# Hybrid attention and retention layer with 32-expert top-4 mixture and gating

A Trainium2 kernel in Tile, and a series of changes to it. Each change is traced through the code, then its result is given.

The kernel runs attention and retention over 512 tokens, adds their projection to the input, routes each token to four of 32 experts, and ends with a gated projection and norms. Weights stream through a rotating set of raw tiles: `prefetch` issues a DMA on SP, and `next_piece` splits the oldest tile into high and low F32R parts for three-term matmuls, while small experts use the raw tile directly through `whole_piece`. For each expert, `up` or `up64` accumulates into PSUM, `act` applies the clamped gate, and `down` or `down64` accumulates into the single `dn` tile. `gated` then scales the result by the routing weight, and `scatter` adds it to `acc` by indirect DMA. Dependency tracking on tiles and slots orders the engines, and `issue_after` adds placement edges on top.

## The inputs

The reference program's inputs, by name, type and shape:

~~~text
x: float32 [1, 512, 1024]
p: float32 [1, 1, 512, 256]
positions: int32 [1, 512]
rel_bias_table: float32 [32, 8]
g_mix_norm: float32 [1, 1024]
w_in: float32 [1, 1024, 2816]
b_in: float32 [1, 2816]
ret_norm_g: float32 [1, 4, 128]
att_sinks: float32 [1, 8]
w_out: float32 [1, 1024, 1024]
g_moe_norm: float32 [1, 1024]
w_router: float32 [1, 1024, 32]
b_router: float32 [1, 32]
w_up: float32 [1, 32, 1024, 2048]
b_up: float32 [1, 32, 2048]
w_down: float32 [1, 32, 1024, 1024]
b_down: float32 [1, 32, 1024]
w_ple_gate: float32 [1, 1024, 1024]
w_ple_proj: float32 [1, 256, 1024]
g_ple_norm: float32 [1, 1024]
g_final: float32 [1024]
~~~

## The kernel

This version passes the check below. Parts that the changes do not touch are left out, as marked.

~~~python
import math
from contextlib import ExitStack, nullcontext
from types import SimpleNamespace
import numpy as np
import concourse.bass as bass
import concourse.tile as tile
from concourse import bass_utils, mybir
from concourse._compat import with_exitstack
F32 = mybir.dt.float32
F32R = mybir.dt.float32r
BF16 = mybir.dt.bfloat16
I32 = mybir.dt.int32
U32 = mybir.dt.uint32
AF = mybir.ActivationFunctionType
ALU = mybir.AluOpType
AX = mybir.AxisListType
PSUM = bass.MemoryType.PSUM
DRAM = bass.MemoryType.DRAM
P = 128
S = 512
NT = S // P
D = 1024
KD = D // P
E = 32
FF = 1024
HR = 4
NEG = -1.0e30
EPS = 1e-5
ALPHA = 1.702
LIMIT = 7.0
S_MAX = float(ALPHA * LIMIT / (1.0 + math.exp(-ALPHA * LIMIT)))
CAP = 96
RAW1, RAW2, RAW3 = 3, 5, 4
FAR = 1000.0
C_ID, C_CAUS, C_IOTA, C_TRI = 0, 128, 256, 384
C_INV, C_KS, C_OS, C_IO32, C_SEL, C_VB, C_BASE = 512, 576, 592, 608, 640, 672, 680
C_SGN, C_HALF, C_EID, C_TOK, C_KEY, C_REV, C_N = 696, 697, 698, 700, 704, 736, 1120
BIG = [c == "L" for c in "LL" + "SLLSL" * 5 + "SLLLS"]
NBIG = sum(BIG)
RANK = [sum(BIG[:t]) if BIG[t] else NBIG + t - sum(BIG[:t]) for t in range(len(BIG))]
CAPS = 64
def _constants():
# ... lines 43 to 68 left out
    c[:, C_SEL:C_SEL + E] = np.tile(np.eye(E), (4, 1))
# ... lines 70 to 81 left out
def hymba_kernel(ctx, tc, x, p, positions, rel_bias_table, g_mix_norm, w_in, b_in, ret_norm_g,
# ... lines 83 to 90 left out
    dram = ctx.enter_context(tc.tile_pool(name="dram", bufs=1, space=DRAM))
    acc = dram.tile([S, D], F32, name="acc")
    xg = dram.tile([S, D], F32, name="xg")
    rev_d = dram.tile([P, 8, 384], F32, name="rev_d")
    slot_d = [dram.tile([CAP * E, 2], F32, name=f"slot_d{k}") for k in range(4)]
    pos_d = dram.tile([E, P, NT], F32, name="pos_d")
    gate_d = dram.tile([E, P, NT], F32, name="gate_d")
    def pool(stack, name, bufs=1, space=None, side=None):
        kw = {}
        if space is not None:
            kw["space"] = space
        if side is not None:
            kw["side"] = side
        return stack.enter_context(tc.tile_pool(name=name, bufs=bufs, reuse_waits="tile", **kw))
# ... lines 105 to 109 left out
    cst = const.tile([P, C_REV], F32, name="cst")
    nc.scalar.dma_start(out=cst[:, 0:P], in_=consts[:, 0:P])
    ident = cst[:, C_ID:C_ID + P]
    R = SimpleNamespace(eid={})
    free = [rawp] * RAW1
    def raw_tile(dt=F32):
        pl_ = free.pop(0)
        return pl_.tile([P, 2048], dt, name="raw"), pl_
    def split(raw, parts=None, dst=None):
        if dst is None:
            wh = whp.tile([P, 2048], F32R, name="wh")
            wl = wlp.tile([P, 2048], F32R, name="wl")
        else:
            wh, wl = dst
        if parts is None:
            parts = [(lambda t: t, lambda t: t)]
        for src, to in parts:
            R.split_act = nc.scalar.activation(to(wh), src(raw), AF.Copy)
            R.split_dve = nc.vector.tensor_tensor(out=to(wl), in0=src(raw), in1=to(wh).bitcast(F32), op=ALU.subtract)
        return wh, wl
    def w_half(w, k0, c0):
        def load(t):
            nc.sync.dma_start(out=t.rearrange("p (k c) -> p k c", k=4),
                              in_=w[k0 * P:(k0 + 4) * P, c0:c0 + 512].rearrange("(k p) c -> p k c", p=P))
        return load
    def w_kv(t):
        nc.sync.dma_start(out=t.rearrange("p (k c) -> p k c", k=8),
                          in_=w_in[:, 2560:2816].rearrange("(k p) c -> p k c", p=P))
    def w_ret(h, k0):
        def load(t):
            tv = t.rearrange("p (k s c) -> p k s c", k=4, s=4)
            src = w_in[k0 * P:(k0 + 4) * P, :].rearrange("(k p) c -> p k c", p=P)
            for s in range(4):
                c0 = s * 512 + h * P
                nc.sync.dma_start(out=tv[:, :, s, :], in_=src[:, :, c0:c0 + P])
        return load
    def expert_of(w, t):
        if t < 2:
            return w[t]
        if t not in R.eid:
            r = RANK[t]
            with tc.issue_after(R.load.ins):
                R.eid[t] = nc.values_load(R.eid_i[0:1, r:r + 1], engines=[mybir.EngineType.SP], min_val=0,
                                          max_val=E - 1)
        return w[bass.ds(R.eid[t], 1)].rearrange("o k c -> (o k) c")
    def w_up_piece(e, k):
        def load(t):
            R.load = nc.sync.dma_start(out=t, in_=expert_of(w_up, e)[k * P:(k + 1) * P, :])
        return load
    def w_down_piece(e, f):
        def load(t):
            src = expert_of(w_down, e)[f * 2 * P:(f + 1) * 2 * P, :].rearrange("(k p) c -> p k c", p=P)
            R.load = nc.sync.dma_start(out=t.rearrange("p (k c) -> p k c", k=2), in_=src)
        return load
    def w_proj_piece(t):
        nc.sync.dma_start(out=t.rearrange("p (k c) -> p k c", k=2),
                          in_=w_ple_proj.rearrange("(k p) c -> p k c", p=P))
    pieces = [w_ret(0, 0), w_ret(0, 4), w_kv, w_half(w_in, 0, 2048), w_half(w_in, 4, 2048)]
# ... lines 168 to 182 left out
    state = {"next": 0, "limit": n_first}
    def prefetch(after=None):
        if free and state["next"] < min(len(pieces), state["limit"]):
            t, pl_ = raw_tile()
            if after is not None:
                nc.scalar.activation(t[:, 0:1], after[:, 0:1], AF.Copy)
            pieces[state["next"]](t)
            queue.append((t, pl_))
            state["next"] += 1
    def next_piece(parts=None, dst=None, more=True):
        t, pl_ = queue.pop(0)
        r = split(t, parts, dst)
        free.append(pl_)
        if more:
            prefetch()
        return r
    def whole_piece(use):
        t, pl_ = queue.pop(0)
        use(t)
        free.append(pl_)
        prefetch()
    def bcast(pl_, src, n, name, eng=None, bufs=1):
        t = pl_.tile([P, n], F32, name=name, bufs=bufs)
        (eng or nc.gpsimd).dma_start(out=t, in_=src.rearrange("(o n) -> o n", o=1).broadcast_to([P, n]))
        return t
    def rstd(ss, n, width, mul=None, table=False):
        v = small.tile([P, width], F32, name=f"rs_v{width}")
        y = small.tile([P, width], F32, name=f"rs_y{width}")
        t = small.tile([P, width], F32, name=f"rs_t{width}")
# ... lines 212 to 220 left out
        def vyy():
            if width == 1:
                nc.vector.scalar_tensor_tensor(t, in0=y, scalar=v, in1=y, op0=ALU.mult, op1=ALU.mult)
            else:
                nc.vector.tensor_tensor(out=t, in0=y, in1=y, op=ALU.mult)
                nc.vector.tensor_tensor(out=t, in0=t, in1=v, op=ALU.mult)
# ... lines 227 to 229 left out
        if not table:
            vyy()
            w = small.tile([P, width], F32, name=f"rs_w{width}")
# ... lines 233 to 238 left out
    def sumsq(src, junk):
        ss = small.tile([P, 1], F32, name="ss")
        nc.scalar.activation(junk, src, AF.Square, accum_out=ss)
        return ss
    def split_ps(t, hi, lo):
        nc.scalar.activation(hi, t, AF.Copy)
        return nc.vector.tensor_tensor(out=lo, in0=t, in1=hi.bitcast(F32), op=ALU.subtract)
    def split_t(tp, src, hi, lo, n=KD):
        for g in range(0, n, 4):
            m = min(4, n - g)
            t = tp.tile([P, 4, P], F32, name="tp")
            for j in range(m):
                nc.tensor.transpose(out=t[:, j, :], in_=src[:, (g + j) * P:(g + j + 1) * P], identity=ident)
            ins = split_ps(t[:, 0:m, :], hi[:, g:g + m, :], lo[:, g:g + m, :])
        return ins
    def mm3(o, lhs, rhs, first, last):
        (ah, al), (bh, bl) = lhs, rhs
        nc.tensor.matmul(o, lhsT=ah, rhs=bh, start=first, stop=False)
        nc.tensor.matmul(o, lhsT=al, rhs=bh, start=False, stop=False)
        nc.tensor.matmul(o, lhsT=ah, rhs=bl, start=False, stop=last)
    def mm4(o, lhs, rhs, first, last):
        for a, b in ((0, 0), (1, 0), (0, 1)):
            for k in range(4):
                nc.tensor.matmul(o, lhsT=lhs(k)[a], rhs=rhs(k)[b], start=(first and (a, b, k) == (0, 0, 0)),
                                 stop=(last and (a, b, k) == (0, 1, 3)))
    def kslice(w, k):
        return w[:, k * 512:(k + 1) * 512]
    def flat(t):
        return t.rearrange("p a b -> p (a b)")
# ... lines 268 to 270 left out
    mix = [raw3.tile([P, 2048], F32R, name="raw").rearrange("p (a k t) -> a p k t", a=2, k=KD) for _ in range(NT)]
# ... lines 272 to 278 left out
    xh = actp.tile([P, KD, S], F32R, name="act_h")
    xl = actp.tile([P, KD, S], F32R, name="act_l")
    bias_c = const.tile([P, 16], F32, name="bias_c")
    pos_i = const.tile([P, NT], I32, name="pos_i")
    nx = ExitStack()
    n1 = pool(nx, "n1", 2)
    xts = [n1.tile([P, D], F32, name="xt", bufs=NT) for _ in range(NT)]
# ... lines 286 to 292 left out
    warm = small.tile([P, 1], F32, name="warm", bufs=1)
# ... lines 294 to 298 left out
    for i in range(NT):
        r = rstd(sumsq(xts[i], n1.tile([P, D], F32, name="xn")), D, 1, table=True)
        xn = n1.tile([P, D], F32, name="xn")
# ... lines 302 to 309 left out
    cos = rot.tile([P, NT, 64], F32, name="cos")
    sin = rot.tile([P, NT, 64], F32, name="sin")
    nsin = rot.tile([P, NT, 64], F32, name="nsin")
    band = at.tile([P, 8, 256], F32, name="band")
    akT = at.tile([P, S], F32, name="akT")
    av = at.tile([P, NT, P], F32, name="av")
    aqT = at.tile([P, 4, S], F32, name="aqT")
    rng_b = rp.tile([P, 512], F32, name="rng_b", bufs=1)
    nc.gpsimd.dma_start(out=rng_b, in_=ret_norm_g.rearrange("o h d -> o (h d)").broadcast_to([P, 512]))
    def side_tables():
        rev_c = at2.tile([P, 512], F32, name="s_sb")[:, 0:384]
        nc.scalar.dma_start(out=rev_c, in_=consts[:, C_REV:C_N])
        tab = at2.tile([P, 512], F32, name="pT")[:, 0:P]
        nc.vector.memset(tab, 0.0)
        nc.vector.memset(tab[32:33, :], 1.0)
        tab8 = small.tile([32, 8, 1], F32, name="tab8", bufs=1)
        nc.gpsimd.dma_start(out=tab8, in_=rel_bias_table.rearrange("b (h o) -> b h o", o=1))
        nc.vector.tensor_copy(out=tab[0:32, :].rearrange("p (h r) -> p h r", r=16), in_=tab8.broadcast_to([32, 8, 16]))
        vec = at2.tile([P, 512], F32, name="pT")[:, 0:P]
# ... lines 329 to 333 left out
        t = tp.tile([P, 4, P], F32, name="tp")
        nc.tensor.transpose(out=t[:, 0, :], in_=vec, identity=ident)
        nc.vector.tensor_copy(out=bias_c, in_=t[:, 0, 0:16])
        t = tp.tile([P, 4, P], F32, name="tp")
        nc.tensor.matmul(t[:, 0:3, :], lhsT=tab, rhs=rev_c, start=True, stop=True)
        rev = at2.tile([P, 512], F32, name="s_sb")[:, 0:384]
# ... lines 340 to 343 left out
    def attention_in():
        wh, wl = next_piece()
        wkv = [w.rearrange("p (k c) -> p k c", k=8) for w in (wh, wl)]
        avT = at2.tile([P, S], F32, name="s_sb")
        for dst, c0, bcol in ((akT, 0, 4), (avT, P, 5)):
            ps = mm.tile([P, 512], F32, name="mm")
# ... lines 350 to 352 left out
        t = tp.tile([P, 4, P], F32, name="tp")
# ... lines 354 to 362 left out
        for j in range(4):
            ps = mm.tile([P, 512], F32, name="mm")
# ... lines 365 to 368 left out
    def rotary_tables():
        pos_f = small.tile([P, NT], F32, name="pos_f", bufs=1)
        nc.vector.tensor_copy(out=pos_f, in_=pos_i)
        ang = rp.tile([P, 2, 256], F32, name="qkT").rearrange("p a b -> p (a b)")[:, 0:256].rearrange("p (i d) -> p i d", i=NT)
# ... lines 373 to 379 left out
        for dst, shift in ((sin, 0.0), (cos, 0.25)):
            nrot = rp.tile([P, 2, P], F32, name="y").rearrange("p a (b d) -> p (a b) d", d=64)
# ... lines 382 to 397 left out
    def attention(nb):
        nk = 1 if nb == 0 else 2
        k0 = max(nb - 1, 0) * P
        o_sb = at2.tile([P, 512], F32, name="o_sb", bufs=1)
        for kv in range(2):
            rows = slice(kv * 64, kv * 64 + 64)
            o_ps = oap.tile([P, 4, P], F32, name="o_ps")
            sm = small.tile([P, 4], F32, name="sm")
            mx = small.tile([P, 4], F32, name="mx")
            nmx = small.tile([P, 4], F32, name="nmx")
            for gp in range(2):
                h0 = kv * 4 + gp * 2
                g2 = slice(gp * 2, gp * 2 + 2)
                s_ps = sps.tile([P, 512], F32, name="s_ps").rearrange("p (a b) -> p a b", a=2)
# ... lines 412 to 414 left out
                s_sb = at2.tile([P, S], F32, name="s_sb").rearrange("p (a b) -> p a b", a=2)
# ... lines 416 to 425 left out
                t = tp.tile([P, 4, P], F32, name="tp")
# ... lines 427 to 429 left out
                pT = at2.tile([P, 512], F32, name="pT").rearrange("p (a b) -> p a b", a=4)
# ... lines 431 to 435 left out
            es = small.tile([P, 4], F32, name="es")
# ... lines 437 to 448 left out
    def retention(h):
        bias = rp.tile([P, 4, P], F32, name="bias", bufs=1)
# ... lines 451 to 454 left out
        for grp in range(2):
            i0 = grp * 2
            u = rp.tile([P, 2, 512], F32, name="u")
            for ii in range(2):
                tok = slice((i0 + ii) * P, (i0 + ii + 1) * P)
                ps = mm.tile([P, 512], F32, name="mm")
# ... lines 461 to 464 left out
            ra = rp.tile([P, 2, 256], F32, name="ra")
            rb = rp.tile([P, 2, 256], F32, name="rb", bufs=1)
# ... lines 467 to 477 left out
            t = tp.tile([P, 4, P], F32, name="tp")
# ... lines 479 to 481 left out
            qkT = rp.tile([P, 2, 256], F32, name="qkT")
            nc.scalar.activation(flat(qkT), flat(t), AF.Copy)
            vs = rp.tile([P, 2, P], F32, name="vs")
            nc.gpsimd.tensor_tensor(out=vs, in0=u[:, :, 256:384], in1=ks[:, i2, h:h + 1].broadcast_to([P, 2, P]),
                                    op=ALU.mult)
            gt = rp.tile([P, 2, P], F32, name="gt")
# ... lines 488 to 491 left out
            o_ps = orp.tile([P, 4, P], F32, name="or_ps")
            for ii in range(2):
                n = i0 + ii
                cs = slice(ii * P, (ii + 1) * P)
                s_ps = sps.tile([P, 512], F32, name="s_ps")
                nc.tensor.matmul(s_ps[:, 0:P], lhsT=qkT[:, 1, cs], rhs=qkT[:, 0, cs], start=True, stop=True)
                sc = rp.tile([P, P], F32, name="sc")
# ... lines 499 to 502 left out
                if n < NT - 1:
                    st = sps.tile([P, 512], F32, name="s_ps")
                    nc.tensor.matmul(st[:, 0:P], lhsT=ra[:, ii, P:2 * P], rhs=vs[:, ii, :], start=True, stop=True)
                    r_new = rp.tile([P, P], F32, name="r_prev")
# ... lines 507 to 511 left out
            ss = small.tile([P, 2], F32, name="ss2")
            for ii in range(2):
                junk = rp.tile([P, P], F32, name="junk", bufs=1)
# ... lines 515 to 517 left out
            y = rp.tile([P, 2, P], F32, name="y")
# ... lines 519 to 521 left out
            t = tp.tile([P, 4, P], F32, name="tp")
# ... lines 523 to 546 left out
    R.bias = rt.tile([P, 1536], F32R, name="bias")
    sv = b_raw[:, 0:1024].rearrange("p (c t) -> p c t", t=2)[:, :, 1]
    nc.gpsimd.tensor_scalar(sv, sv, 1.0, None, op0=ALU.add)
    b_hi = whp.tile([P, 2048], F32R, name="wh")
# ... lines 551 to 555 left out
    state["limit"] = n_moe
    while free:
        prefetch()
    free.append(b_pool)
    prefetch()
    ident_b = const.tile([P, P], BF16, name="ident_b")
    tri_b = const.tile([P, P], BF16, name="tri_b")
    ones_b = const.tile([P, P], BF16, name="ones_b")
    base_b = const.tile([P, 6], BF16, name="base_b")
    nc.gpsimd.tensor_copy(out=ident_b, in_=ident)
    nc.gpsimd.tensor_copy(out=tri_b, in_=cst[:, C_TRI:C_TRI + P])
    nc.gpsimd.memset(ones_b, 1.0)
    nc.gpsimd.tensor_copy(out=base_b, in_=cst[:, C_BASE:C_BASE + 6])
    sel = const.tile([P, E], F32R, name="sel")
    nc.scalar.activation(sel[:, 0:2], cst[:, C_SEL:C_SEL + 2], AF.Copy)
    same = const.tile([P, P], F32, name="same")
    nc.gpsimd.memset(same, 0.0)
    for v in range(2):
        nc.gpsimd.memset(same[v * 64:v * 64 + 64, v * 64:v * 64 + 64], 1.0)
    iota = cst[:, C_IOTA:C_IOTA + P]
    io32 = cst[:, C_IO32:C_IO32 + E]
    vb = cst[:, C_VB:C_VB + 8].rearrange("p (i c) -> p i c", c=2)
    posm = rt.tile([P, NT, E], F32, name="posm")
    gates = rt.tile([P, NT, E], F32, name="gates")
    cap_r = rt.tile([P, E], F32, name="cap_r")
    R.eid_i = rt.tile([P, E], I32, name="eid_i")
    msk_b = rt.tile([P, NT, E], BF16, name="msk_b")
    v_all = rt.tile([P, NT, 2, 6], BF16, name="v_all")
    pay = rt.tile([P, NT, 4, 2], F32, name="pay")
    slots = rt.tile([P, E, 2], F32, name="slots")
    slot_i = rt.tile([P, E], I32, name="slot_i")
    nblk = rt.tile([P, E], I32, name="nblk")
    xe = [rt.tile([P, D], F32, name=f"xe{j}") for j in range(2)]
# ... lines 589 to 591 left out
    def fill_v(v, pos_neg, gate, r0, r1, eng):
        eng.tensor_copy(out=v[..., 3], in_=gate)
        eng.tensor_tensor(out=r0, in0=gate, in1=v[..., 3], op=ALU.subtract)
        eng.tensor_copy(out=v[..., 4], in_=r0)
        eng.tensor_tensor(out=r1, in0=r0, in1=v[..., 4], op=ALU.subtract)
        eng.tensor_copy(out=v[..., 5], in_=r1)
    tl = pool(px, "tl", 2, side="right")
    h1 = tl.tile([P, NT, D], F32, name="h1", bufs=1)
    for i in range(NT):
        nc.gpsimd.dma_start(out=h1[:, i, :], in_=x_v[:, i, :])
    g_moe = xe[1]
    nc.gpsimd.dma_start(out=g_moe, in_=g_moe_norm[0].rearrange("(o n) -> o n", o=1).broadcast_to([P, D]))
    b_rt = bcast(tl, b_router[0], E, "b_rt")
    wr = tl.tile([P, KD, E], F32, name="wr", bufs=1)
    nc.gpsimd.dma_start(out=wr, in_=w_router.rearrange("(k p) e -> p k e", p=P))
    nc.gpsimd.tensor_tensor(out=wr, in0=wr, in1=bias_c[:, 6:14].rearrange("p (k o) -> p k o", o=1).broadcast_to([P, KD, E]),
                            op=ALU.mult)
    for c in range(2):
        nc.gpsimd.tensor_copy(out=v_all[:, :, :, c], in_=vb[:, :, c:c + 1].broadcast_to([P, NT, 2]))
    oh_all = tl.tile([P, NT, 4, E], F32, name="oh_all", bufs=1)
    nc.gpsimd.memset(slots, 0.0)
    for k in range(4):
        nc.gpsimd.tensor_copy(out=pay[:, :, k, 0], in_=cst[:, C_TOK:C_TOK + NT])
    def route_tile(i, logits):
        top_v = small.tile([P, 8], F32, name="top_v")
        top_i = small.tile([P, 8], U32, name="top_i")
        top_f = small.tile([P, 4], F32, name="top_f")
        nv = small.tile([P, 1], F32, name="nv")
        gk = small.tile([P, 4], F32, name="gk")
        gs = small.tile([P, 1], F32, name="gs")
        nc.vector.max(out=top_v, in_=logits)
        nc.vector.max_index(out=top_i, in_max=top_v, in_values=logits)
        nc.vector.tensor_copy(out=top_f, in_=top_i[:, 0:4])
        oh = oh_all[:, i]
        nc.vector.tensor_tensor(out=oh, in0=io32.rearrange("p (o e) -> p o e", o=1).broadcast_to([P, 4, E]),
                                in1=top_f.rearrange("p (k o) -> p k o", o=1).broadcast_to([P, 4, E]), op=ALU.is_equal)
        msk = tl.tile([P, E], F32, name="msk")
        nc.vector.tensor_reduce(out=msk, in_=oh.rearrange("p k e -> p e k"), op=ALU.add, axis=AX.X)
        nc.vector.tensor_copy(out=msk_b[:, i, :], in_=msk)
        nc.gpsimd.tensor_scalar(nv, top_v[:, 0:1], -1.0, None, op0=ALU.mult)
        nc.scalar.activation(gk, top_v[:, 0:4], AF.Exp, bias=nv, accum_out=gs)
        nc.vector.reciprocal(out=gs, in_=gs)
        nc.vector.tensor_scalar(gk, gk, gs, None, op0=ALU.mult)
        nc.gpsimd.tensor_copy(out=pay[:, i, :, 1], in_=gk)
        t = tp.tile([P, 4, P], F32, name="tp")
        o = t[:, 0, 0:E]
        for j in range(i):
            nc.tensor.matmul(o, lhsT=ones_b, rhs=msk_b[:, j, :], start=(j == 0), stop=False)
        nc.tensor.matmul(o, lhsT=tri_b, rhs=msk_b[:, i, :], start=(i == 0), stop=True)
        nc.vector.scalar_tensor_tensor(posm[:, i, :], in0=msk, scalar=-FAR, in1=o, op0=ALU.mult, op1=ALU.add)
        nc.vector.tensor_scalar(v_all[:, i, 0:2, 2], o[:, 0:2], -1.0, None, op0=ALU.mult)
        og = tl.tile([P, 4, E], F32, name="og", bufs=1)
        nc.gpsimd.tensor_tensor(out=og, in0=oh, in1=gk.rearrange("p (k o) -> p k o", o=1).broadcast_to([P, 4, E]), op=ALU.mult)
        nc.vector.tensor_reduce(out=gates[:, i, :], in_=og.rearrange("p k e -> p e k"), op=ALU.add, axis=AX.X)
        fill_v(v_all[:, i, 0:2], None, gates[:, i, 0:2], tl.tile([P, 2], F32, name="r0"), tl.tile([P, 2], F32, name="r1"),
               nc.gpsimd)
    lg = tl.tile([P, NT, E], F32, name="lg", bufs=1)
    hs = [[None, None] for _ in range(NT)]
    for c in range(2):
        cs = slice(c * 512, (c + 1) * 512)
        ws = {1: next_piece(), 0: next_piece()}
        for i in range(NT):
            tok = slice(i * P, (i + 1) * P)
            ps = mm.tile([P, 512], F32, name="mm") if i % 2 == 0 else sps.tile([P, 512], F32, name="s_ps")
            order = [4, 5, 6, 7, 0, 1, 2, 3]
            for k in order:
                mm3(ps, (mix[i][0][:, k, :], mix[i][1][:, k, :]), [kslice(w, k % 4) for w in ws[k // 4]],
                    k == order[0], k == order[-1])
            if c == 1:
                free.append(raw3)
                prefetch()
            nc.vector.tensor_tensor(out=h1[:, i, cs], in0=ps, in1=h1[:, i, cs], op=ALU.add)
            t = tp.tile([P, 4, P], F32, name="tp")
            for j in range(4):
                k = c * 4 + j
                nc.tensor.transpose(out=t[:, j, :], in_=h1[:, i, k * P:(k + 1) * P], identity=ident)
            hs[i][c] = small.tile([P, 1], F32, name="hs", bufs=8)
            ht = tl.tile([P, 4, P], F32, name="hT")
            nc.scalar.activation(flat(ht), h1[:, i, cs], AF.Square, scale=1.0 / 32.0, accum_out=hs[i][c])
            nc.scalar.activation(ht, t, AF.Copy)
            o = oap.tile([P, 4, P], F32, name="o_ps")[:, 0, 0:E]
# ... lines 673 to 676 left out
            else:
                nc.vector.tensor_tensor(out=lg[:, i, :], in0=o, in1=lg[:, i, :], op=ALU.add)
                xn = tl.tile([P, D], F32, name="xn")
                for cc in range(2):
                    cs = slice(cc * 512, (cc + 1) * 512)
                    nc.gpsimd.tensor_tensor(out=xn[:, cs], in0=h1[:, i, cs], in1=g_moe[:, cs], op=ALU.mult)
                r = rstd(hs[i], None, 1)
                R.last_act = nc.scalar.activation(xn, xn, AF.Copy, scale=r)
                logits = tl.tile([P, E], F32, name="logits")
                nc.vector.scalar_tensor_tensor(logits, in0=lg[:, i, :], scalar=r, in1=b_rt, op0=ALU.mult, op1=ALU.add)
                nc.sync.dma_start(out=xg[tok, :], in_=xn)
                nc.sync.dma_start(out=acc[tok, :], in_=h1[:, i, :])
                route_tile(i, logits)
    def route(posm_ap, v_ap):
        sm = R.sa.tile([P, NT, P], BF16, name="slot_m")
        nc.vector.tensor_tensor(out=sm, in0=iota.rearrange("p (o s) -> p o s", o=1).broadcast_to([P, NT, P]),
                                in1=posm_ap.broadcast_to([P, NT, P]), op=ALU.is_equal)
        t = R.tp.tile([P, 4, P], F32, name="tp")
        idx = small.tile([P, 1], I32, name="idx", bufs=4)
        ig = small.tile([P, 2], F32, name="ig", bufs=4)
        for c in range(2):
            o = t[:, 0, c * 3:c * 3 + 3]
            nc.tensor.matmul(o, lhsT=ident_b, rhs=base_b[:, c * 3:c * 3 + 3], start=True, stop=False)
            for i in range(NT):
                nc.tensor.matmul(o, lhsT=sm[:, i, :], rhs=v_ap[:, i, c * 3:c * 3 + 3], start=False, stop=(i == NT - 1))
            nc.vector.tensor_reduce(out=ig[:, c:c + 1], in_=o, op=ALU.add, axis=AX.X)
            if c == 0:
                R.last = nc.vector.tensor_copy(out=idx, in_=ig[:, 0:1])
        return idx, ig[:, 1:2]
    def gather(idx, dst, n, h=1):
        return nc.gpsimd.indirect_dma_start(out=dst[0:n, 0:D // h], out_offset=None,
                                     in_=xg.rearrange("s (h d) -> (s h) d", h=h),
                                     in_offset=bass.IndirectOffsetOnAxis(ap=idx[0:n, :], axis=0),
                                     bounds_check=S * h - 1, oob_is_err=False)
    def prep(src):
        h, l = R.sa.tile([P, KD, P], F32R, name="xTh", bufs=1), R.sa.tile([P, KD, P], F32R, name="xTl", bufs=1)
        R.prep = split_t(R.tp, src, h, l)
        return h, l
    def transposed64(src, dst, scale=1.0):
        t = R.tp.tile([P, 4, P], F32, name="tp")
        for j in range(4):
            nc.tensor.transpose(out=t[:, j, :], in_=src[:, j * P:(j + 1) * P], identity=ident)
        nc.scalar.activation(dst.rearrange("p (v j) s -> p j v s", v=2), t.rearrange("p j (v s) -> p j v s", v=2), AF.Copy,
                             scale=scale)
        return dst
    def prep64(src):
        h = R.sa.tile([P, KD, P], F32R, name="xTh", bufs=1).bitcast(F32)[:, 0:4, :]
        return transposed64(src, h.rearrange("p j (v s) -> p (j v) s", v=2))
    def act_t64(a):
        return transposed64(a, R.sb.tile([P, KD, 64], F32, name="aT64", bufs=1), 1.0 / ALPHA)
    def add_bias(o, e, c0, n, **kw):
        for c in range(0, n, 512):
            for v in range(2):
                rows = slice(v * 64, v * 64 + 64)
                m = nc.tensor.matmul(o[v][:, c:c + 512], lhsT=sel[rows, RANK[e]:RANK[e] + 1].broadcast_to([64, P]),
                                     rhs=R.bias[rows, c0 + c:c0 + c + 512], **kw)
        return m
    def up_tile():
        return R.up.tile([P, 1024], F32, name="up")
    def up(xT, piece, e):
        h = [up_tile(), up_tile()]
        for k in range(KD):
            wh, wl = piece(k)
            for a, w in ((xT[0], wh), (xT[1], wh), (xT[0], wl)):
                for n in range(4):
                    nc.tensor.matmul(h[n // 2][:, n % 2 * 512:n % 2 * 512 + 512], lhsT=a[:, k, :],
                                     rhs=w[:, n * 512:(n + 1) * 512], start=(k == 0 and a is xT[0] and w is wh), stop=False)
        R.up_end = add_bias(h, e, 0, 1024, start=False, stop=True)
        return h
    def bias64(o, e, c0):
        s2 = R.sa.tile([P, P], F32R, name="sel2")
        nc.scalar.activation(s2, same, AF.Copy, scale=sel[:, RANK[e]:RANK[e] + 1].bitcast(F32))
        for c in range(0, o.shape[1], 512):
            nc.tensor.matmul(o[:, c:c + 512], lhsT=s2, rhs=R.bias[:, c0 + c:c0 + c + 512], start=True, stop=False)
    def pairs64(o, xT, k, w, last):
        n = w.shape[1] // 2
        for c in range(0, n, 512):
            for v in range(2):
                R.pair = nc.tensor.matmul(o[v * 64:v * 64 + 64, c:c + 512], lhsT=xT[:, k, :],
                                          rhs=w[:, v * n + c:v * n + c + 512], start=False, stop=last, tile_position=(0, v * 64))
    def up64(xT, e):
        h = up_tile()
        bias64(h, e, 0)
        for k in range(KD):
            whole_piece(lambda w: pairs64(h, xT, k, w, k == KD - 1))
        R.up_end = R.pair
        return [h]
    def down64(aT, e):
        o = R.dn.tile([P, D], F32, name="dn")[:, 0:512]
        with tc.issue_after(R.up_end.ins):
            bias64(o, e, 1024)
        for f in range(4):
            def use(w):
                for kk in range(2):
                    pairs64(o, aT, f * 2 + kk, w[:, kk * D:(kk + 1) * D], f * 2 + kk == KD - 1)
            whole_piece(use)
        return o
    def act(h):
        sg = R.sb.tile([P, FF], F32, name="sg", bufs=1)
        a = R.sb.tile([P, FF], F32, name="a", bufs=1)
        for v, h_ in enumerate(h):
            hv = h_.rearrange("p (c t) -> p c t", t=2)
            cs = slice(v * 512, (v + 1) * 512)
            nc.scalar.activation(sg[:, cs], hv[:, :, 0], AF.Silu, scale=ALPHA)
            nc.vector.tensor_scalar(a[:, cs], hv[:, :, 1], LIMIT + 1.0, 1.0 - LIMIT, op0=ALU.min, op1=ALU.max)
            R.act = nc.vector.scalar_tensor_tensor(a[:, cs], in0=sg[:, cs], scalar=S_MAX, in1=a[:, cs], op0=ALU.min,
                                                   op1=ALU.mult)
        return a
    def halves(t, n):
        return [v.rearrange("p (k s) -> p k s", k=n) for v in t.rearrange("p (a s) -> a p s", a=2)]
    def act_t(a, dst=None):
        h, l = dst or [R.sb.tile([P, KD, P], F32R, name=n, bufs=1) for n in ("aTh", "aTl")]
        for g in range(2):
            t = R.tp.tile([P, 4, P], F32, name="tp")
            for j in range(4):
                k = g * 4 + j
                nc.tensor.transpose(out=t[:, j, :], in_=a[:, k * P:(k + 1) * P], identity=ident)
            g4 = slice(g * 4, g * 4 + 4)
            nc.scalar.activation(h[:, g4, :], t, AF.Copy, scale=1.0 / ALPHA)
            nc.vector.scalar_tensor_tensor(flat(l[:, g4, :]), in0=flat(t), scalar=1.0 / ALPHA,
                                           in1=flat(h[:, g4, :]).bitcast(F32), op0=ALU.mult, op1=ALU.subtract)
        return h, l
    def down(aT, piece, e):
        o = R.dn.tile([P, D], F32, name="dn")
        with tc.issue_after(R.up_end.ins):
            add_bias([o[:, 0:512], o[:, 512:D]], e, 1024, 512, start=True, stop=False)
        for f in range(4):
            wh, wl = piece(f)
            for kk in range(2):
                k = f * 2 + kk
                for a, w in ((aT[0], wh), (aT[1], wh), (aT[0], wl)):
                    for n in range(2):
                        nc.tensor.matmul(o[:, n * 512:(n + 1) * 512], lhsT=a[:, k, :],
                                         rhs=w[:, kk * 1024 + n * 512:kk * 1024 + (n + 1) * 512],
                                         start=False, stop=(k == KD - 1 and w is wl))
        return o
    def gated(o, gate):
        y = R.sb.tile([P, D], F32, name="y")
        nc.scalar.activation(y[:, 0:o.shape[1]], o, AF.Copy, scale=gate)
        return y
    def scatter(y, idx, n, h=1):
        nc.gpsimd.indirect_dma_start(out=acc.rearrange("s (h d) -> (s h) d", h=h),
                                     out_offset=bass.IndirectOffsetOnAxis(ap=idx[0:n, :], axis=0),
                                     in_=y[0:n, 0:D // h], in_offset=None, bounds_check=S * h - 1, oob_is_err=False,
                                     compute_op=ALU.add)
    R.sa, R.sb, R.tp = tl, tl, tp
    routes = {}
    def static_gather(e):
        if e < 2:
            routes[e] = route(posm[:, :, e:e + 1], v_all[:, :, e, :])
        else:
            r = RANK[e]
            routes[e] = slot_i[:, r:r + 1], slots[:, r, 1:2]
        R.last_pool = gather(routes[e][0], xe[e % 2], CAP if BIG[e] else P, 1 if BIG[e] else 2)
    static_gather(0)
    static_gather(1)
    t = tp.tile([P, 4, P], F32, name="tp")
# ... lines 834 to 836 left out
    key = tl.tile([P, E], F32, name="key", bufs=1)
    nc.vector.scalar_tensor_tensor(key, in0=o, scalar=float(E), in1=cst[:, C_KEY:C_KEY + E], op0=ALU.mult, op1=ALU.add)
    cmp = tl.tile([P, E], F32, name="cmp", bufs=1)
    kc = small.tile([P, 2], F32, name="kc", bufs=1)
    nc.vector.tensor_tensor(out=cmp, in0=key, in1=cst[:, C_SEL:C_SEL + E], op=ALU.mult)
    nc.vector.tensor_reduce(out=kc[:, 0:1], in_=cmp, op=ALU.add, axis=AX.X)
    lt = tl.tile([P, E], BF16, name="lt", bufs=1)
    nc.vector.tensor_scalar(lt, key, kc[:, 0:1], None, op0=ALU.is_lt)
    rank4 = t[:, 2, 0:E]
    nc.tensor.matmul(rank4, lhsT=ones_b, rhs=lt, start=True, stop=True)
    nc.vector.tensor_scalar(cmp, key, kc[:, 0:1], None, op0=ALU.is_gt)
    nc.vector.tensor_reduce(out=kc[:, 1:2], in_=cmp, op=ALU.add, axis=AX.X)
    perm = tl.tile([P, E], F32, name="perm", bufs=1)
    nc.vector.tensor_scalar(perm, io32, kc[:, 1:2], None, op0=ALU.is_equal)
    u = t[:, 1, 0:E]
    nc.tensor.matmul(u, lhsT=cst[:, C_EID:C_EID + 1].broadcast_to([P, P]), rhs=perm, start=True, stop=True)
    base_r = tl.tile([P, 1, E], F32, name="base_r", bufs=1)
    nc.vector.tensor_scalar(base_r[:, 0, :], rank4, 0.25, FAR * E, op0=ALU.mult, op1=ALU.add)
    val = tl.tile([P, NT, E], F32, name="val", bufs=1)
    nc.vector.scalar_tensor_tensor(val, in0=posm, scalar=float(E), in1=base_r.broadcast_to([P, NT, E]), op0=ALU.mult,
                                   op1=ALU.add)
    nc.vector.tensor_tensor(out=oh_all, in0=oh_all, in1=val.rearrange("p i (k e) -> p i k e", k=1).broadcast_to([P, NT, 4, E]),
                            op=ALU.mult)
    dest_f = small.tile([P, NT * 4], F32, name="dest_f", bufs=1)
    nc.vector.tensor_reduce(out=dest_f, in_=oh_all.rearrange("p i k e -> p (i k) e"), op=ALU.add, axis=AX.X)
    dest = small.tile([P, NT * 4], I32, name="dest", bufs=1)
    nc.vector.tensor_copy(out=dest, in_=dest_f)
# ... lines 864 to 872 left out
    more = tl.tile([P, E], F32, name="cmp", bufs=1)
    nc.vector.tensor_tensor(out=more, in0=o, in1=cap_r, op=ALU.subtract)
    nb_f = tl.tile([P, NT, E], F32, name="nb_f", bufs=1)
    for j in range(NT):
        nc.vector.tensor_scalar(nb_f[:, j, :], more, float(j * P), None, op0=ALU.is_gt)
    nb_s = tl.tile([P, E], F32, name="msk")
    nc.vector.tensor_reduce(out=nb_s, in_=nb_f.rearrange("p j e -> p e j"), op=ALU.add, axis=AX.X)
    nc.vector.tensor_copy(out=nblk, in_=nb_s)
    nb_m = small.tile([P, 1], F32, name="nb_m", bufs=1)
    nc.vector.tensor_reduce(out=nb_m, in_=nb_s, op=ALU.max, axis=AX.X)
    any_blk = rt.tile([P, 1], I32, name="any_blk")
    nc.vector.tensor_copy(out=any_blk, in_=nb_m)
    def read_slots():
        tab = R.sb.tile([P, D], F32, name="y")[:, 0:8 * E].rearrange("p (k f) -> p k f", k=4)
        half = R.sb.tile([P, D], F32, name="y")[:, NBIG:E]
        for k in range(4):
            nc.gpsimd.dma_start(out=tab[0:CAP, k, :], in_=slot_d[k].rearrange("(s e) c -> s (e c)", e=E))
        with tc.issue_after(R.act.ins):
            nc.vector.tensor_reduce(out=slots.rearrange("p e c -> p (e c)")[0:CAP], in_=tab[0:CAP].rearrange("p k f -> p f k"),
                                    op=ALU.add, axis=AX.X)
        nc.gpsimd.dma_start(out=slots[64:P, NBIG:E, :], in_=slots[0:64, NBIG:E, :])
        nc.vector.tensor_scalar(slot_i[0:CAP, 0:NBIG], slots[0:CAP, 0:NBIG, 0], 512.0, None, op0=ALU.add)
        nc.vector.tensor_scalar(half, slots[:, NBIG:E, 0], 2.0, 1024.0, op0=ALU.mult, op1=ALU.add)
        nc.vector.tensor_scalar(slot_i[:, NBIG:E], half, cst[:, C_HALF:C_HALF + 1], None, op0=ALU.add)
    px.close()
    def open_pools(stack, tag, dn=True):
        R.sa = pool(stack, f"{tag}_sa", 2)
        R.sb = pool(stack, f"{tag}_sb", 2)
        R.up = pool(stack, f"{tag}_up", 2, PSUM)
        if dn:
            R.dn = pool(stack, f"{tag}_dn", 1, PSUM)
        R.tp = pool(stack, f"{tag}_tp", 2, PSUM)
    mx = ctx.enter_context(ExitStack())
    open_pools(mx, "moe")
    with tc.issue_after(R.last.ins), tc.issue_after(R.last_act.ins):
        ahead = [next_piece() for _ in range(2)]
        with tc.issue_after(R.split_dve.ins):
            xT = prep(xe[0])
        nc.scalar.activation(warm, warm, AF.Silu)
    with tc.issue_after(R.prep.ins):
        ahead.append(next_piece())
    aT = None
    for e in range(E + 1):
        if e < E:
            def piece(k, e=e):
                if ahead:
                    return ahead.pop(0)
                with tc.issue_after(R.act.ins) if (e, k) == (1, 2) else nullcontext():
                    return next_piece()
            if 0 < e < E - 2:
                static_gather(e + 2)
            h = up(xT, piece, e) if BIG[e] else up64(xT, e)
            a = act(h)
            if e == 0:
                read_slots()
                static_gather(2)
            if e + 1 < E:
                xT = (prep if BIG[e + 1] else prep64)(xe[(e + 1) % 2])
        if e == E - 1:
            last = raw_tile()
            aT_last = act_t64(a)
        if e == E:
            tmp = raw_tile()
            p_sb = tmp[0][:, 0:D].rearrange("p (i d) -> p i d", i=NT)
            nc.sync.dma_start(out=p_sb, in_=p.rearrange("(i p) d -> p i d", p=P))
# ... lines 938 to 953 left out
    w_pr, *ws = [next_piece(more=False) for _ in range(3)]
    def project(ps, js):
        for j in js:
            for c in range(2):
                tok = slice(j * P, (j + 1) * P)
                for k in range(2):
                    mm3(ps[:, (j - js[0]) * D + c * 512:(j - js[0]) * D + (c + 1) * 512], (ph[:, k, tok], pl[:, k, tok]),
                        [w[:, k * D + c * 512:k * D + (c + 1) * 512] for w in w_pr], k == 0, k == 1)
        for j in js:
            nc.scalar.activation(proj[j], ps[:, (j - js[0]) * D:(j - js[0] + 1) * D], AF.Copy)
    project(R.dn.tile([P, D], F32, name="dn"), (0,))
# ... lines 965 to 970 left out
    with tc.If(any_v > 0), ExitStack() as sx:
# ... lines 972 to 978 left out
        pe = ov.tile([P, NT], F32, name="pe")
        ge = ov.tile([P, NT], F32, name="ge")
        with tc.For_i(0, E, 1) as ev:
# ... lines 982 to 985 left out
            with tc.For_i(0, n_e, 1):
                nc.vector.tensor_scalar(pe, pe, -float(P), None, op0=ALU.add)
                v = ov.tile([P, NT, 6], BF16, name="v")
# ... lines 989 to 991 left out
                fill_v(v, None, ge, ov.tile([P, NT], F32, name="r0"), ov.tile([P, NT], F32, name="r1"), nc.vector)
                idx, gate = route(pe.rearrange("p (i o) -> p i o", o=1), v)
                xd = R.sb.tile([P, D], F32, name="y")
                nc.gpsimd.memset(xd, 0.0)
                gather(idx, xd, P)
                xTd = prep(xd)
                def product(o, lhs, w, b, plus, c0=0):
                    for n in range(o.shape[1] // 512):
                        os = slice(n * 512, (n + 1) * 512)
# ... lines 1001 to 1033 left out
    def transposed(i):
        hT[i] = ep2.tile([P, KD, P], F32R, name="hh"), ep2.tile([P, KD, P], F32R, name="hl")
        split_t(tp, h2[i], *hT[i])
    def gate(i, c, parts=1):
        n = 512 // parts
        for j in range(parts):
            cs = slice(c * 512 + j * n, c * 512 + (j + 1) * n)
            ps = mm.tile([P, 512], F32, name="mm", bufs=4)[:, 0:n]
# ... lines 1042 to 1044 left out
            sig = ep2.tile([P, 512], F32, name="sig")[:, 0:n]
# ... lines 1046 to 1048 left out
            ss = small.tile([P, 1], F32, name="ss_e", bufs=8)
# ... lines 1050 to 1052 left out
    def finish(i):
# ... lines 1054 to 1059 left out
        for c in range(2):
            cs = slice(c * 512, (c + 1) * 512)
            ss.append(small.tile([P, 1], F32, name="ss_f", bufs=4))
# ... lines 1063 to 1067 left out
        for c in range(2):
            cs = slice(c * 512, (c + 1) * 512)
            o = ep2.tile([P, 512], F32, name="o", bufs=4)
# ... lines 1071 to 1076 left out
    project(mm.tile([P, D], F32, name="dn"), (3,))
# ... lines 1078 to 1090 left out
_INS = ['x', 'p', 'positions', 'rel_bias_table', 'g_mix_norm', 'w_in', 'b_in', 'ret_norm_g', 'att_sinks', 'w_out',
        'g_moe_norm', 'w_router', 'b_router', 'w_up', 'b_up', 'w_down', 'b_down', 'w_ple_gate', 'w_ple_proj',
        'g_ple_norm', 'g_final']
_OUTS = [((1, 512, 1024), 'float32')]
def kernel(**inputs):
# ... lines 1096 to 1102 left out
    for name, a in [(n, inputs[n]) for n in _INS] + [("consts", _constants())]:
        a = _np.ascontiguousarray(a)
        arrays[f"in_{name}_dram"] = a
        args.append(nc.dram_tensor(f"in_{name}_dram", a.shape, _mybir.dt.from_np(a.dtype), kind="ExternalInput").ap())
    for i, (shape, dtype) in enumerate(_OUTS):
        dt = _mybir.dt.from_np(_np.dtype(dtype))
        args.append(nc.dram_tensor(f"out_{i}_dram", shape, dt, kind="ExternalOutput").ap())
# ... lines 1110 to 1114 left out
~~~

## The check

Each version is built for the chip and then run in the instruction-level simulator with its race detector on. The run must end, and the outputs must be finite and agree with the reference within bounds. A version can fail by a data race (a PSUM bank conflict among them), a semaphore race, a deadlock, NaN or inf, wrong values, a read of memory that it has not written, or a refusal by the build. The simulator fills memory that was never written with NaN and refuses most reads of bytes that still belong to an earlier tile. Tile gives a tile its slot at its first write; tiles of one tag take their slots in the order in which the code first writes them, while other ready work may be reordered; a deadlock over slots is found when the kernel is built.

## Change 1, to the kernel above

~~~diff
--- before.py
+++ after.py
@@ -148,18 +148,16 @@
             return w[t]
         if t not in R.eid:
             r = RANK[t]
-            with tc.issue_after(R.load.ins):
-                R.eid[t] = nc.values_load(R.eid_i[0:1, r:r + 1], engines=[mybir.EngineType.SP], min_val=0,
-                                          max_val=E - 1)
+            R.eid[t] = nc.values_load(R.eid_i[0:1, r:r + 1], engines=[mybir.EngineType.SP], min_val=0, max_val=E - 1)
         return w[bass.ds(R.eid[t], 1)].rearrange("o k c -> (o k) c")
     def w_up_piece(e, k):
         def load(t):
-            R.load = nc.sync.dma_start(out=t, in_=expert_of(w_up, e)[k * P:(k + 1) * P, :])
+            nc.sync.dma_start(out=t, in_=expert_of(w_up, e)[k * P:(k + 1) * P, :])
         return load
     def w_down_piece(e, f):
         def load(t):
-            src = expert_of(w_down, e)[f * 2 * P:(f + 1) * 2 * P, :].rearrange("(k p) c -> p k c", p=P)
-            R.load = nc.sync.dma_start(out=t.rearrange("p (k c) -> p k c", k=2), in_=src)
+            nc.sync.dma_start(out=t.rearrange("p (k c) -> p k c", k=2),
+                              in_=expert_of(w_down, e)[f * 2 * P:(f + 1) * 2 * P, :].rearrange("(k p) c -> p k c", p=P))
         return load
     def w_proj_piece(t):
         nc.sync.dma_start(out=t.rearrange("p (k c) -> p k c", k=2),
@@ -609,7 +607,6 @@
     for c in range(2):
         nc.gpsimd.tensor_copy(out=v_all[:, :, :, c], in_=vb[:, :, c:c + 1].broadcast_to([P, NT, 2]))
     oh_all = tl.tile([P, NT, 4, E], F32, name="oh_all", bufs=1)
-    nc.gpsimd.memset(slots, 0.0)
     for k in range(4):
         nc.gpsimd.tensor_copy(out=pay[:, :, k, 0], in_=cst[:, C_TOK:C_TOK + NT])
     def route_tile(i, logits):
@@ -728,9 +725,8 @@
         for c in range(0, n, 512):
             for v in range(2):
                 rows = slice(v * 64, v * 64 + 64)
-                m = nc.tensor.matmul(o[v][:, c:c + 512], lhsT=sel[rows, RANK[e]:RANK[e] + 1].broadcast_to([64, P]),
-                                     rhs=R.bias[rows, c0 + c:c0 + c + 512], **kw)
-        return m
+                nc.tensor.matmul(o[v][:, c:c + 512], lhsT=sel[rows, RANK[e]:RANK[e] + 1].broadcast_to([64, P]),
+                                 rhs=R.bias[rows, c0 + c:c0 + c + 512], **kw)
     def up_tile():
         return R.up.tile([P, 1024], F32, name="up")
     def up(xT, piece, e):
@@ -741,7 +737,7 @@
                 for n in range(4):
                     nc.tensor.matmul(h[n // 2][:, n % 2 * 512:n % 2 * 512 + 512], lhsT=a[:, k, :],
                                      rhs=w[:, n * 512:(n + 1) * 512], start=(k == 0 and a is xT[0] and w is wh), stop=False)
-        R.up_end = add_bias(h, e, 0, 1024, start=False, stop=True)
+        add_bias(h, e, 0, 1024, start=False, stop=True)
         return h
     def bias64(o, e, c0):
         s2 = R.sa.tile([P, P], F32R, name="sel2")
@@ -752,19 +748,17 @@
         n = w.shape[1] // 2
         for c in range(0, n, 512):
             for v in range(2):
-                R.pair = nc.tensor.matmul(o[v * 64:v * 64 + 64, c:c + 512], lhsT=xT[:, k, :],
-                                          rhs=w[:, v * n + c:v * n + c + 512], start=False, stop=last, tile_position=(0, v * 64))
+                nc.tensor.matmul(o[v * 64:v * 64 + 64, c:c + 512], lhsT=xT[:, k, :], rhs=w[:, v * n + c:v * n + c + 512],
+                                 start=False, stop=last, tile_position=(0, v * 64))
     def up64(xT, e):
         h = up_tile()
         bias64(h, e, 0)
         for k in range(KD):
             whole_piece(lambda w: pairs64(h, xT, k, w, k == KD - 1))
-        R.up_end = R.pair
         return [h]
     def down64(aT, e):
         o = R.dn.tile([P, D], F32, name="dn")[:, 0:512]
-        with tc.issue_after(R.up_end.ins):
-            bias64(o, e, 1024)
+        bias64(o, e, 1024)
         for f in range(4):
             def use(w):
                 for kk in range(2):
@@ -798,8 +792,7 @@
         return h, l
     def down(aT, piece, e):
         o = R.dn.tile([P, D], F32, name="dn")
-        with tc.issue_after(R.up_end.ins):
-            add_bias([o[:, 0:512], o[:, 512:D]], e, 1024, 512, start=True, stop=False)
+        add_bias([o[:, 0:512], o[:, 512:D]], e, 1024, 512, start=True, stop=False)
         for f in range(4):
             wh, wl = piece(f)
             for kk in range(2):
@@ -882,18 +875,16 @@
     nc.vector.tensor_reduce(out=nb_m, in_=nb_s, op=ALU.max, axis=AX.X)
     any_blk = rt.tile([P, 1], I32, name="any_blk")
     nc.vector.tensor_copy(out=any_blk, in_=nb_m)
-    def read_slots():
-        tab = R.sb.tile([P, D], F32, name="y")[:, 0:8 * E].rearrange("p (k f) -> p k f", k=4)
-        half = R.sb.tile([P, D], F32, name="y")[:, NBIG:E]
-        for k in range(4):
-            nc.gpsimd.dma_start(out=tab[0:CAP, k, :], in_=slot_d[k].rearrange("(s e) c -> s (e c)", e=E))
-        with tc.issue_after(R.act.ins):
-            nc.vector.tensor_reduce(out=slots.rearrange("p e c -> p (e c)")[0:CAP], in_=tab[0:CAP].rearrange("p k f -> p f k"),
-                                    op=ALU.add, axis=AX.X)
-        nc.gpsimd.dma_start(out=slots[64:P, NBIG:E, :], in_=slots[0:64, NBIG:E, :])
-        nc.vector.tensor_scalar(slot_i[0:CAP, 0:NBIG], slots[0:CAP, 0:NBIG, 0], 512.0, None, op0=ALU.add)
-        nc.vector.tensor_scalar(half, slots[:, NBIG:E, 0], 2.0, 1024.0, op0=ALU.mult, op1=ALU.add)
-        nc.vector.tensor_scalar(slot_i[:, NBIG:E], half, cst[:, C_HALF:C_HALF + 1], None, op0=ALU.add)
+    tab = tl.tile([P, 4, 2 * E], F32, name="tab", bufs=1)
+    for k in range(4):
+        nc.gpsimd.dma_start(out=tab[0:CAP, k, :], in_=slot_d[k].rearrange("(s e) c -> s (e c)", e=E))
+    R.slots = nc.vector.tensor_reduce(out=slots.rearrange("p e c -> p (e c)")[0:CAP], in_=tab[0:CAP].rearrange("p k f -> p f k"),
+                                      op=ALU.add, axis=AX.X)
+    nc.gpsimd.dma_start(out=slots[64:P, NBIG:E, :], in_=slots[0:64, NBIG:E, :])
+    nc.vector.tensor_scalar(slot_i[0:CAP, 0:NBIG], slots[0:CAP, 0:NBIG, 0], 512.0, None, op0=ALU.add)
+    half = tl.tile([P, E], F32, name="cmp", bufs=1)[:, NBIG:E]
+    nc.vector.tensor_scalar(half, slots[:, NBIG:E, 0], 2.0, 1024.0, op0=ALU.mult, op1=ALU.add)
+    nc.vector.tensor_scalar(slot_i[:, NBIG:E], half, cst[:, C_HALF:C_HALF + 1], None, op0=ALU.add)
     px.close()
     def open_pools(stack, tag, dn=True):
         R.sa = pool(stack, f"{tag}_sa", 2)
@@ -919,13 +910,10 @@
                     return ahead.pop(0)
                 with tc.issue_after(R.act.ins) if (e, k) == (1, 2) else nullcontext():
                     return next_piece()
-            if 0 < e < E - 2:
+            if e + 2 < E:
                 static_gather(e + 2)
             h = up(xT, piece, e) if BIG[e] else up64(xT, e)
             a = act(h)
-            if e == 0:
-                read_slots()
-                static_gather(2)
             if e + 1 < E:
                 xT = (prep if BIG[e + 1] else prep64)(xe[(e + 1) % 2])
         if e == E - 1:
~~~

The change moves the slot-table reading ahead of `px.close()`, into `tl` tiles, issues `static_gather(2)` before the first `up`, drops several `issue_after` edges and removes the memset of `slots`. Two things are to be checked: whether every row of `slots` that `gated` reads as a scale has been written, and whether `half` takes the single `cmp` slot only after the last read of `more`.

`slots` has 128 rows and 32 ranks. `R.slots` reduces into `[0:CAP]`, rows 0 to 95 of every rank. The DMA `out=slots[64:P, NBIG:E, :]` covers rows 64 to 127, but only for ranks from `NBIG` up. `BIG` holds 2 + 15 + 3 = 20 true entries, so without the memset rows 96 to 127 of ranks 0 to 19 have no writer. Expert 2 is small, rank 20, fully written. Expert 3 is big, rank 2: `static_gather` hands on `slots[:, r, 1:2]`, and `gated` uses it as `scale=gate` over all 128 partitions of `y`. The last 32 lanes read bytes that only earlier users of that space can have filled.

`cmp` has one slot. `more` is read by four `nb_f` compares; `half` is traced after them, and its first write takes the slot when those reads release it. That place holds.

On a chip the stale scales would spoil only rows without a token, since `slot_i[0:CAP, 0:NBIG]` indexes none of them. The simulator refuses the read of `slots`.

Verdict: it reads memory that it has not written, or goes out of bounds.

Result: the version read memory that it had not written, or went out of bounds.

~~~text
RuntimeError: Attempt to read data for sbuf tensor slots_2051 (id: 333) accessed memory that's potentially conflicting with
  - aqT_275 (line 314, id: 55)
~~~

## Change 2, to the kernel above

~~~diff
--- before.py
+++ after.py
@@ -759,12 +759,10 @@
         bias64(h, e, 0)
         for k in range(KD):
             whole_piece(lambda w: pairs64(h, xT, k, w, k == KD - 1))
-        R.up_end = R.pair
         return [h]
     def down64(aT, e):
         o = R.dn.tile([P, D], F32, name="dn")[:, 0:512]
-        with tc.issue_after(R.up_end.ins):
-            bias64(o, e, 1024)
+        bias64(o, e, 1024)
         for f in range(4):
             def use(w):
                 for kk in range(2):
@@ -798,8 +796,7 @@
         return h, l
     def down(aT, piece, e):
         o = R.dn.tile([P, D], F32, name="dn")
-        with tc.issue_after(R.up_end.ins):
-            add_bias([o[:, 0:512], o[:, 512:D]], e, 1024, 512, start=True, stop=False)
+        add_bias([o[:, 0:512], o[:, 512:D]], e, 1024, 512, start=True, stop=False)
         for f in range(4):
             wh, wl = piece(f)
             for kk in range(2):
~~~

The change lets the bias matmuls of `down` and `down64` be scheduled without an edge behind `R.up_end`, and stops `up64` from setting it. Two things are to be checked: whether the single `dn` slot is written by a bias matmul only after the previous expert's output has been read, and whether each bias matmul still precedes every accumulating matmul into its `dn` banks.

`R.dn` is opened with one buffer, and `o = R.dn.tile([P, D], F32, name="dn")` is 4 KiB per partition, two PSUM banks. Its first write is the bias matmul, so that matmul takes the slot, and it gets it only after every access to the previous `dn` tile, including the activation in `gated` that reads `o`. That read needs the previous `down` matmuls and nothing of the `up` that the bias may now pass, so no circle forms. The PSUM page of the Trainium skill limits the clearing of a starting matmul to its own bank. The two `up` tiles hold four banks, `tp` two and `dn` two, so an early bias clears nothing of `up`.

`add_bias` puts one `start=True` matmul into each 512-column half; `bias64` puts one into the single bank of `down64`. All later matmuls there have `start=False` and write the same columns. Write-after-write tracking keeps them behind the bias, and the Trainium skill's TensorE page states that matmuls start and complete in program order. The sums begin from the bias.

Verdict: it passes the check.

Result: the version passed the check.

## Change 3, to the kernel above

~~~diff
--- before.py
+++ after.py
@@ -609,6 +609,9 @@
     for c in range(2):
         nc.gpsimd.tensor_copy(out=v_all[:, :, :, c], in_=vb[:, :, c:c + 1].broadcast_to([P, NT, 2]))
     oh_all = tl.tile([P, NT, 4, E], F32, name="oh_all", bufs=1)
+    zero_b = tl.tile([P, P], BF16, name="zero_b", bufs=1)
+    nc.gpsimd.memset(zero_b, 0.0)
+    first = [orp.tile([P, 4, P], F32, name="or_ps"), sps.tile([P, 512], F32, name="s_ps").rearrange("p (k s) -> p k s", k=4)]
     nc.gpsimd.memset(slots, 0.0)
     for k in range(4):
         nc.gpsimd.tensor_copy(out=pay[:, :, k, 0], in_=cst[:, C_TOK:C_TOK + NT])
@@ -652,14 +655,15 @@
         ws = {1: next_piece(), 0: next_piece()}
         for i in range(NT):
             tok = slice(i * P, (i + 1) * P)
-            ps = mm.tile([P, 512], F32, name="mm") if i % 2 == 0 else sps.tile([P, 512], F32, name="s_ps")
+            ps = mm.tile([P, 512], F32, name="mm")
             order = [4, 5, 6, 7, 0, 1, 2, 3]
             for k in order:
                 mm3(ps, (mix[i][0][:, k, :], mix[i][1][:, k, :]), [kslice(w, k % 4) for w in ws[k // 4]],
                     k == order[0], k == order[-1])
             if c == 1:
                 free.append(raw3)
-                prefetch()
+                if i < NT - 1:
+                    prefetch()
             nc.vector.tensor_tensor(out=h1[:, i, cs], in0=ps, in1=h1[:, i, cs], op=ALU.add)
             t = tp.tile([P, 4, P], F32, name="tp")
             for j in range(4):
@@ -676,7 +680,7 @@
                 nc.vector.tensor_copy(out=lg[:, i, :], in_=o)
             else:
                 nc.vector.tensor_tensor(out=lg[:, i, :], in0=o, in1=lg[:, i, :], op=ALU.add)
-                xn = tl.tile([P, D], F32, name="xn")
+                xn = tl.tile([P, D], F32, name="xn", bufs=NT - 1) if i < NT - 1 else xe[0]
                 for cc in range(2):
                     cs = slice(cc * 512, (cc + 1) * 512)
                     nc.gpsimd.tensor_tensor(out=xn[:, cs], in0=h1[:, i, cs], in1=g_moe[:, cs], op=ALU.mult)
@@ -687,8 +691,18 @@
                 nc.sync.dma_start(out=xg[tok, :], in_=xn)
                 nc.sync.dma_start(out=acc[tok, :], in_=h1[:, i, :])
                 route_tile(i, logits)
+                hot = tl.tile([P, P], F32, name="hot")
+                R.last = nc.vector.tensor_tensor(out=hot, in0=iota, in1=posm[:, i, 0:1].broadcast_to([P, P]),
+                                                 op=ALU.is_equal)
+                if i == 0:
+                    for t in first:
+                        nc.tensor.matmul(t, lhsT=zero_b, rhs=tri_b.rearrange("p (o s) -> p o s", o=1).broadcast_to([P, 4, P]),
+                                         start=True, stop=False)
+                for k in range(KD):
+                    nc.tensor.matmul(first[k // 4][:, k % 4, :], lhsT=xn[:, k * P:(k + 1) * P], rhs=hot, start=False,
+                                     stop=(i == NT - 1 and k % 4 == 3))
     def route(posm_ap, v_ap):
-        sm = R.sa.tile([P, NT, P], BF16, name="slot_m")
+        sm = R.sa.tile([P, NT, P], BF16, name="slot_m", bufs=1)
         nc.vector.tensor_tensor(out=sm, in0=iota.rearrange("p (o s) -> p o s", o=1).broadcast_to([P, NT, P]),
                                 in1=posm_ap.broadcast_to([P, NT, P]), op=ALU.is_equal)
         t = R.tp.tile([P, 4, P], F32, name="tp")
@@ -701,7 +715,7 @@
                 nc.tensor.matmul(o, lhsT=sm[:, i, :], rhs=v_ap[:, i, c * 3:c * 3 + 3], start=False, stop=(i == NT - 1))
             nc.vector.tensor_reduce(out=ig[:, c:c + 1], in_=o, op=ALU.add, axis=AX.X)
             if c == 0:
-                R.last = nc.vector.tensor_copy(out=idx, in_=ig[:, 0:1])
+                nc.vector.tensor_copy(out=idx, in_=ig[:, 0:1])
         return idx, ig[:, 1:2]
     def gather(idx, dst, n, h=1):
         return nc.gpsimd.indirect_dma_start(out=dst[0:n, 0:D // h], out_offset=None,
@@ -827,9 +841,16 @@
         else:
             r = RANK[e]
             routes[e] = slot_i[:, r:r + 1], slots[:, r, 1:2]
-        R.last_pool = gather(routes[e][0], xe[e % 2], CAP if BIG[e] else P, 1 if BIG[e] else 2)
+        if e:
+            gather(routes[e][0], xe[e % 2], CAP if BIG[e] else P, 1 if BIG[e] else 2)
+    x0, x0_pool = raw_tile(F32R)
+    x0 = [v.rearrange("p (k s) -> p k s", k=KD) for v in x0.rearrange("p (a s) -> a p s", a=2)]
+    with tc.issue_after(R.last.ins), tc.issue_after(R.last_act.ins):
+        ahead = [next_piece()]
+        for g in range(2):
+            R.prep = split_ps(first[g], x0[0][:, g * 4:g * 4 + 4, :], x0[1][:, g * 4:g * 4 + 4, :])
+    static_gather(1)
     static_gather(0)
-    static_gather(1)
     t = tp.tile([P, 4, P], F32, name="tp")
     o = t[:, 0, 0:E]
     for j in range(NT):
@@ -852,7 +873,7 @@
     nc.tensor.matmul(u, lhsT=cst[:, C_EID:C_EID + 1].broadcast_to([P, P]), rhs=perm, start=True, stop=True)
     base_r = tl.tile([P, 1, E], F32, name="base_r", bufs=1)
     nc.vector.tensor_scalar(base_r[:, 0, :], rank4, 0.25, FAR * E, op0=ALU.mult, op1=ALU.add)
-    val = tl.tile([P, NT, E], F32, name="val", bufs=1)
+    val = tl.tile([P, NT, E], F32, name="nb_f", bufs=1)
     nc.vector.scalar_tensor_tensor(val, in0=posm, scalar=float(E), in1=base_r.broadcast_to([P, NT, E]), op0=ALU.mult,
                                    op1=ALU.add)
     nc.vector.tensor_tensor(out=oh_all, in0=oh_all, in1=val.rearrange("p i (k e) -> p i k e", k=1).broadcast_to([P, NT, 4, E]),
@@ -904,13 +925,10 @@
         R.tp = pool(stack, f"{tag}_tp", 2, PSUM)
     mx = ctx.enter_context(ExitStack())
     open_pools(mx, "moe")
-    with tc.issue_after(R.last.ins), tc.issue_after(R.last_act.ins):
-        ahead = [next_piece() for _ in range(2)]
-        with tc.issue_after(R.split_dve.ins):
-            xT = prep(xe[0])
-        nc.scalar.activation(warm, warm, AF.Silu)
+    nc.scalar.activation(warm, warm, AF.Silu)
     with tc.issue_after(R.prep.ins):
-        ahead.append(next_piece())
+        ahead += [next_piece() for _ in range(2)]
+    xT = x0
     aT = None
     for e in range(E + 1):
         if e < E:
@@ -924,6 +942,8 @@
             h = up(xT, piece, e) if BIG[e] else up64(xT, e)
             a = act(h)
             if e == 0:
+                free.append(x0_pool)
+                prefetch()
                 read_slots()
                 static_gather(2)
             if e + 1 < E:
~~~

The change builds expert 0's transposed input during routing, by one-hot matmuls into two PSUM tiles, and splits it into a raw tile instead of gathering it. Two things are to be checked: whether `x0` obtains its raw slot without a circular wait against `prefetch` and holds it through `up`, and whether both `first` tiles keep their sums from the `zero_b` matmuls until `split_ps`.

`while free: prefetch()` leaves `free` empty, and each `next_piece` appends one pool and takes it back. At c = 1, `free.append(raw3)` runs four times and `prefetch()` three, so `raw_tile(F32R)` pops the remaining `raw3` entry, whose slot the last `mm3` read of `mix` releases. The first write of `x0` is `split_ps`, fed by matmuls on `xn` and `hot` that need no piece requested later. Later prefetches reuse the slot of the piece just split. `free.append(x0_pool)` stands after `up`, so the next tile there follows the last reader of `x0`. No circle exists.

Each `first` tile is 512 fp32 columns, one bank. At i = 0 one `zero_b` matmul per tile, `start=True`, writes zeros over the whole bank and sets its bits. The 4 × 8 matmuls after it, sixteen per bank, have `start=False` and add; by the Trainium skill's PSUM page bits are cleared by a starting matmul in that bank or by a transpose of 1- or 2-byte elements into it, and neither follows here. `ps` now comes from `mm` alone, so no loop tile asks for an `s_ps` or `or_ps` slot before `split_ps` reads both sums.

Verdict: it passes the check.

Result: the version passed the check.
